# A change to a kernel

A Trainium2 kernel in Tile for eight cores. Each change is traced through the code before it is run; then its result is given, and at the end why.

## The inputs

From the reference program:

~~~python
D_MODEL = 1024
BATCH = 1
SEQ = 512
DEPTH = 1
D_RNN = D_MODEL
RNN_BLOCKS = 8
RNN_BLOCK_W = D_RNN // RNN_BLOCKS
CONV_RNN = 4
RG_LRU_C = 8.0
DIFF_HEADS = 4
DIFF_HEAD_DIM = 64
DIFF_QK = DIFF_HEADS * 2 * DIFF_HEAD_DIM
DIFF_WIDTH = DIFF_HEADS * 2 * DIFF_HEAD_DIM
FOX_HEADS = 8
FOX_HEAD_DIM = 64
FOX_WIDTH = FOX_HEADS * FOX_HEAD_DIM
N_BUCKETS = 32
MAX_EXACT = N_BUCKETS // 2
MAX_DISTANCE = 128
Q_BLOCK = 128
D_FF = ((8 * D_MODEL // 3 + 127) // 128) * 128
CONV_FFN = 3
N_BRANCH = 3
EPS = 1e-6
IN_WIDTHS = (D_RNN, D_RNN, DIFF_QK, DIFF_QK, DIFF_WIDTH, FOX_WIDTH, FOX_WIDTH, FOX_WIDTH, FOX_HEADS, N_BRANCH * D_MODEL)
N_IN = int(sum(IN_WIDTHS))
IN_SPLITS = tuple(int(v) for v in np.cumsum(IN_WIDTHS)[:-1])
kernel_name = "hybrid_rglru_diffattn_fox_gated_trunk"
~~~

The reference program's inputs, by name, type and shape, before any split over the cores:

~~~text
x: bfloat16 [1, 512, 1024]
norm1_g: bfloat16 [1, 1024]
w_in: bfloat16 [1, 1024, 8200]
rnn_conv_w: bfloat16 [1, 4, 1024]
rnn_conv_b: bfloat16 [1, 1024]
rg_w_r: bfloat16 [1, 8, 128, 128]
rg_b_r: bfloat16 [1, 1024]
rg_w_i: bfloat16 [1, 8, 128, 128]
rg_b_i: bfloat16 [1, 1024]
rg_a: bfloat16 [1, 1024]
diff_lq1: bfloat16 [1, 64]
diff_lk1: bfloat16 [1, 64]
diff_lq2: bfloat16 [1, 64]
diff_lk2: bfloat16 [1, 64]
diff_subln_g: bfloat16 [1, 128]
rel_bias: bfloat16 [32, 4]
fox_b_f: bfloat16 [1, 8]
gate_b: bfloat16 [1, 3, 1024]
w_br_rnn: bfloat16 [1, 1024, 1024]
w_br_diff: bfloat16 [1, 512, 1024]
w_br_fox: bfloat16 [1, 512, 1024]
w_out: bfloat16 [1, 1024, 1024]
norm2_g: bfloat16 [1, 1024]
ffn_up: bfloat16 [1, 1024, 5632]
ffn_conv_w: bfloat16 [1, 3, 5632]
ffn_conv_b: bfloat16 [1, 5632]
ffn_down: bfloat16 [1, 2816, 1024]
final_g: bfloat16 [1024]
~~~

## The kernel

This version passes the check below.

~~~python
import math
import numpy as np
import ml_dtypes
import concourse.bass as bass
import concourse.tile as tile
from concourse import mybir
BF = mybir.dt.bfloat16
F32 = mybir.dt.float32
HF = mybir.dt.float16
A = mybir.AluOpType
AF = mybir.ActivationFunctionType
AX = mybir.AxisListType
C8 = ("core_a", "core_b", "hbm")
NEG = -1.0e30
LNEXP = "natural_log_exp_and_others"
TANHEXP = "exp_and_others"
def input_shard_spec():
    return {
        "rnn_conv_w": (None, None, C8),
        "rnn_conv_b": (None, C8),
        "rg_w_r": (None, C8, None, None),
        "rg_b_r": (None, C8),
        "rg_w_i": (None, C8, None, None),
        "rg_b_i": (None, C8),
        "rg_a": (None, C8),
        "rel_bias": (None, ("core_a", "core_b")),
        "fox_b_f": (None, C8),
        "gate_b": (None, None, C8),
        "norm2_g": (None, C8),
        "final_g": (C8,),
        "w_br_rnn": (None, None, C8),
        "w_br_diff": (None, None, C8),
        "w_br_fox": (None, None, C8),
        "w_out": (None, None, C8),
        "ffn_down": (None, None, C8),
    }
def _bucket(n):
    if n < 16:
        return n
    v = 16 + int(np.float32(np.log(np.float32(n) / np.float32(16.0))) / np.float32(math.log(8.0)) * np.float32(16.0))
    return min(v, 31)
def _consts():
    i = np.arange(128)
    ident = (i[:, None] == i[None, :]).astype(np.float32)
    anti = (i[:, None] + i[None, :] == 127).astype(np.float32)
    mask = np.where(i[None, :] > i[:, None], NEG, 0.0).astype(np.float32)
    tri = (i[:, None] <= i[None, :]).astype(np.float32)
    pack = np.concatenate([ident, anti, mask, tri], axis=1).astype(ml_dtypes.bfloat16)
    oh = np.zeros((33, 768), np.float32)
    for y in range(767):
        d = 511 - y
        if d < 0:
            oh[32, y] = 1.0
        else:
            oh[_bucket(d), y] = 1.0
    return pack, oh.astype(ml_dtypes.bfloat16)
def kernel(tc, ins, outs):
    nc = tc.nc
    out = outs[0]
    ins = {k: v[tuple(slice(None) for _ in v.shape)] for k, v in ins.items()}
    pack, oh = _consts()
    pack_d = nc.inline_tensor(pack, name="cpack")
    oh_d = nc.inline_tensor(oh, name="coh")
    u_d = nc.dram_tensor("u_scratch", [1, 768], BF)
    NH = 2
    W = 512 // NH
    TH = 4 // NH
    LAM0 = 0.8 - 0.6 * math.exp(0.0)
    ROWS = [(0, 128), (128, 128), (256, 96)]
    with tc.sbuf_pool(name="const", bufs=1) as cp, tc.sbuf_pool(name="wts", bufs=1) as wp, \
            tc.sbuf_pool(name="act", bufs=1) as ap_, tc.sbuf_pool(name="recv", bufs=1) as rp, \
            tc.sbuf_pool(name="tmp", bufs=2) as tp, tc.psum_pool(name="ps", bufs=1) as pp, \
            tc.manual_schedule(engines={mybir.EngineType.PE, mybir.EngineType.Activation, mybir.EngineType.Pool, mybir.EngineType.DVE}):
        x_t = [ap_.tile([128, 1024], BF, name=f"x_t{t}", tag=f"row{t}") for t in range(4)]
        xs = ins["x"][0].rearrange("(t p) c -> p t c", p=128)
        cpk = cp.tile([128, 4, 128], BF, name="cpk")
        mhalf = cp.tile([128, 8], F32, name="mhalf")
        nc.vector.memset(mhalf[:], -0.5)
        for t in (0, 1, 3):
            nc.sync.dma_start(out=x_t[t][:], in_=xs[:, t, :])
        nc.scalar.dma_start(out=cpk[:], in_=pack_d[:, :].rearrange("p (a b) -> p a b", a=4))
        nc.scalar.dma_start(out=x_t[2][:], in_=xs[:, 2, :])
        nc.scalar.preload_act_table_set(LNEXP)
        relc = cp.tile([33, 1], BF, name="relc")
        nc.vector.memset(relc[32:33, :], NEG)
        nc.sync.dma_start(out=relc[0:32, :], in_=ins["rel_bias"])
        oh_sb = cp.tile([33, 768], BF, name="oh_sb")
        nc.sync.dma_start(out=oh_sb[:], in_=oh_d[:, :])
        NP = 12
        prow = cp.tile([NP, 128], BF, name="prow")
        g1row = cp.tile([8, 128], BF, name="g1row")
        nc.gpsimd.dma_start(out=g1row[:], in_=ins["norm1_g"][0].rearrange("(a b) -> a b", b=128))
        nc.gpsimd.dma_start(out=prow[0:1, :], in_=ins["rg_a"])
        nc.gpsimd.dma_start(out=prow[1:5, :], in_=ins["rnn_conv_w"][0])
        nc.gpsimd.dma_start(out=prow[5:6, :], in_=ins["rnn_conv_b"])
        nc.gpsimd.dma_start(out=prow[6:7, :], in_=ins["rg_b_r"])
        nc.gpsimd.dma_start(out=prow[7:8, :], in_=ins["rg_b_i"])
        nc.gpsimd.dma_start(out=prow[8:11, :], in_=ins["gate_b"][0])
        nc.gpsimd.dma_start(out=prow[11:12, :], in_=ins["diff_subln_g"])
        pid = nc.partition_id()
        BUFS = {"mm": 2, "s": 2, "t": 2, "o": 2}
        def psum(tag, shape=(128, 512), dt=F32):
            return pp.tile(list(shape), dt, name=tag, tag=tag, bufs=BUFS[tag])
        def mm_ps(shape=(128, 512)):
            return psum("mm", shape)
        yr_all = [rp.tile([128, 8, 256], HF, name=f"yr_all{c}") for c in range(2)]
        yd_all = [rp.tile([128, 8, 128], HF, name=f"yd_all{c}") for c in range(2)]
        yf_all = [rp.tile([64, 8, 256], HF, name=f"yf_all{c}") for c in range(2)]
        m_all = [rp.tile([128, 8, W], BF, name=f"m_all{c}") for c in range(NH)]
        x1_all = [rp.tile([128, 8, W], BF, name=f"x1_all{c}") for c in range(NH)]
        ss_all = [rp.tile([128, 8, TH], F32, name=f"ss_all{c}") for c in range(NH)]
        h_all = [[rp.tile([ROWS[j][1], 8, W], BF, name=f"h_all{c}_{j}") for j in range(3)] for c in range(NH)]
        x2_all = [rp.tile([128, 8, 128], BF, name=f"x2_all{t}") for t in range(4)]
        ss3_all = [rp.tile([128, 8, 1], F32, name=f"ss3_all{t}") for t in range(4)]
        shared = [*yr_all, *yd_all, *yf_all, *m_all, *x1_all, *ss_all, *[t for l in h_all for t in l], *x2_all, *ss3_all]
        with tc.collective(replica_groups=[list(range(8))], shared_outs=[t[:] for t in shared], sems=NH * 9 + 8) as cc:
            sem_i = [0]
            def ag(dst, src, pat="R p f -> S p R f"):
                k = sem_i[0]
                sem_i[0] += 1
                inc = cc.remote_dma_broadcast_einops(dst, src, remote_sem=cc.sems[k], repeat=pat)
                cc.wait_inc(cc.sems[k], inc, acquire=[dst])
            ident, anti, maskn, tri = (cpk[:, i, :] for i in range(4))
            w_in = ins["w_in"][0]
            def wslice(dst, src, off, n):
                nc.sync.dma_start(out=dst, in_=src[:, bass.ds(off, n)].rearrange("(k p) c -> p k c", p=128))
            def wtile(name, n=128, tag=None):
                return wp.tile([128, 8, n], BF, name=name, tag=tag or name)
            ident16 = cp.tile([128, 128], HF, name="ident16")
            onesb = cp.tile([128, 128], BF, name="onesb")
            nc.vector.memset(onesb[:], 1.0)
            wz = ap_.tile([128, 512], BF, name="wz", tag="kT")
            nc.vector.memset(wz[:], 0.0)
            onesf = cp.tile([128, 128], F32, name="onesf")
            nc.vector.memset(onesf[:], 1.0)
            ccol = ap_.tile([128, 4, 128], HF, name="ccol")
            nc.vector.memset(ccol[:], 0.0)
            qz = [ap_.tile([128, 256], HF, name=f"qz{c}") for c in range(2)]
            for c in range(2):
                nc.vector.memset(qz[c][:], 0.0)
            xp = ap_.tile([128, 515], HF, name="xp")
            nc.vector.memset(xp[:, 0:3], 0.0)
            qaug = ap_.tile([128, 512], HF, name="qaug")
            kaug = ap_.tile([128, 512], HF, name="kaug")
            nc.vector.memset(qaug[:], 0.0)
            for i in range(3):
                wps = psum("o", (128, 512))
                nc.tensor.matmul(wps[:], lhsT=onesb[:], rhs=wz[:], start=True, stop=True)
            ss = ap_.tile([128, 4], F32, name="ss")
            rstd = ap_.tile([128, 4], F32, name="rstd")
            diag = ap_.tile([128, 4, 128], HF, name="diag")
            hT = [ap_.tile([128, 2, 512], HF, name=f"hT{i}") for i in range(4)]
            rb = ap_.tile([128, 512], HF, name="rb")
            ssb = ap_.tile([128, 4], F32, name="ssb")
            junk = [ap_.tile([128, 1024], BF, name="junk", tag=f"a{k}") for k in ("v", "2")]
            def stat(t):
                nc.scalar.activation(junk[0][:, 0:512], x_t[t][:, 0:512], AF.Square, scale=1.0 / 32, accum_out=ss[:, t:t + 1])
                nc.vector.scalar_tensor_tensor(junk[1][:, 0:512], x_t[t][:, 512:1024], 1.0 / 1024, x_t[t][:, 512:1024], A.mult, A.mult, accum_out=ssb[:, t:t + 1])
            def rstd1(h):
                h2 = slice(2 * h, 2 * h + 2)
                nc.vector.scalar_tensor_tensor(ss[:, h2], ss[:, h2], 1e-6, ssb[:, h2], A.add, A.add)
                nc.gpsimd.tensor_tensor(rstd[:, h2], ss[:, h2], mhalf[:, 0:2], A.pow)
            def mkdiag(t):
                nc.vector.tensor_scalar(diag[:, t, :], ident, rstd[:, t:t + 1], None, A.mult)
            def raw_t(t, pss):
                for kp in range(4):
                    for k2 in range(2):
                        kd = kp * 2 + k2
                        nc.tensor.transpose(pss[kp][:, k2, (t % 2) * 128:(t % 2 + 1) * 128], x_t[t][:, kd * 128:(kd + 1) * 128], ident)
            def raw_evac(hh_, pss, kps):
                for kp in kps:
                    dst = hT[kp][:, :, hh_ * 256:(hh_ + 1) * 256]
                    if kp % 2 == 0:
                        nc.vector.tensor_tensor(dst, pss[kp][:], g1[:, 2 * kp:2 * kp + 2].unsqueeze(2).to_broadcast([128, 2, 256]), A.mult)
                    else:
                        for k2 in range(2):
                            kd = 2 * kp + k2
                            nc.scalar.activation(dst[:, k2, :], pss[kp][:, k2, :], AF.Copy, scale=g1[:, kd:kd + 1])
            g1 = cp.tile([128, 8], F32, name="g1")
            stat(0)
            stat(1)
            rstd1(0)
            h0 = [psum(tag, (128, 2, 256), BF) for tag in ("mm", "s", "mm", "s")]
            raw_t(0, h0)
            gps = psum("t", (128, 8), BF)
            nc.tensor.transpose(gps[:], g1row[:], ident[0:8, 0:8])
            nc.vector.tensor_copy(g1[:], gps[:])
            raw_t(1, h0)
            raw_evac(0, h0, range(4))
            h1 = [psum(tag, (128, 2, 256), BF) for tag in ("t", "t", "o", "o")]
            raw_t(2, h1)
            raw_t(3, h1)
            stat(2)
            raw_evac(1, h1, range(4))
            stat(3)
            u_sb = cp.tile([1, 768], BF, name="u_sb")
            for lo, n in ((0, 512), (512, 256)):
                ups_ = psum("s", (1, n))
                nc.tensor.matmul(ups_[:], lhsT=relc[:], rhs=oh_sb[:, lo:lo + n], start=True, stop=True)
                nc.scalar.activation(u_sb[:, lo:lo + n], ups_[:], AF.Copy)
            def ls_a(e, zz):
                nc.vector.scalar_tensor_tensor(e, zz, -1.0, zz, A.mult, A.min)
                nc.scalar.activation(e, e, AF.Exp)
            def ls_b(e):
                nc.scalar.activation(e, e, AF.Ln, bias=1.0)
            def ls_c(dst, e, zz):
                nc.vector.scalar_tensor_tensor(dst, zz, 0.0, e, A.min, A.subtract)
            pps = psum("t", (128, NP), BF)
            nc.tensor.transpose(pps[:], prow[:], ident[0:NP, 0:NP])
            pc = cp.tile([128, NP], F32, name="pc")
            nc.vector.tensor_copy(pc[:], pps[:])
            cw, cb = pc[:, 1:5], pc[:, 5:6]
            nc.vector.tensor_copy(ident16[:], ident)
            ident16 = ident16[:]
            mkdiag(0)
            mkdiag(1)
            rstd1(1)
            lnh = cp.tile([128, 1], F32, name="lnh")
            nc.gpsimd.memset(lnh[:], math.log(0.5))
            cdiag = cp.tile([128, 4, 128], HF, name="cdiag")
            for j in range(4):
                nc.vector.tensor_scalar(cdiag[:, j, :], ident, cw[:, j:j + 1], None, A.mult)
            z = ap_.tile([128, 4], F32, name="z")
            lsa = cp.tile([128, 1], F32, name="lsa")
            lse1 = cp.tile([128, 1], F32, name="lse1")
            ls_a(lse1[:], pc[:, 0:1])
            ls_b(lse1[:])
            mkdiag(2)
            mkdiag(3)
            pch = cp.tile([128, 5], F32, name="pch")
            nc.vector.tensor_scalar(pch[:], pc[:, 6:11], 0.5, None, A.mult)
            sgl = cp.tile([128, 1], F32, name="sgl")
            nc.vector.tensor_scalar(sgl[:], pc[:, 11:12], 1.0 - LAM0, None, A.mult)
            ls_c(lsa[:], lse1[:], pc[:, 0:1])
            sp4 = cp.tile([128, 2], F32, name="sp4")
            nc.vector.tensor_scalar(sp4[:, 0:1], lsa[:], 4.0, None, A.mult)
            nc.vector.tensor_scalar(sp4[:, 1:2], lsa[:], 8.0, None, A.mult)
            w_xr, w_v, w_dk, w_dq, w_fqk, w_gr = wtile("w_xr"), wtile("w_v", 193), wtile("w_dk"), wtile("w_dq"), wtile("w_fqk"), wtile("w_gr")
            w_g = wp.tile([128, 8, 3, 128], BF, name="w_g")
            wslice(w_xr[:], w_in, pid * 128, 128)
            wslice(w_v[:, :, 192:193], w_in, pid + 5120, 1)
            wslice(w_v[:, :, 0:128], w_in, (pid // 2) * 128 + 3072, 128)
            wslice(w_v[:, :, 128:192], w_in, pid * 64 + 4608, 64)
            bf_c = cp.tile([128, 1], BF, name="bf_c")
            nc.sync.dma_start(out=bf_c[:], in_=ins["fox_b_f"].to_broadcast([128, 1]))
            wslice(w_dk[:], w_in, (pid // 2) * 128 + 2560, 128)
            wr = wp.tile([128, 2, 128], BF, name="wr")
            nc.sync.dma_start(out=wr[:, 0, :], in_=ins["rg_w_r"][0, 0])
            nc.sync.dma_start(out=wr[:, 1, :], in_=ins["rg_w_i"][0, 0])
            wslice(w_dq[:], w_in, (pid // 2) * 128 + 2048, 128)
            nc.sync.dma_start(out=u_d[:, :], in_=u_sb[:])
            fprow = cp.tile([4, 2, 352], BF, name="fprow")
            nc.sync.dma_start(out=fprow[0:3], in_=ins["ffn_conv_w"][0].rearrange("j (g c) -> j g c", g=2)[:, :, bass.ds(pid * 352, 352)])
            nc.sync.dma_start(out=fprow[3:4], in_=ins["ffn_conv_b"].rearrange("j (g c) -> j g c", g=2)[:, :, bass.ds(pid * 352, 352)])
            prow2 = cp.tile([2, 128], BF, name="prow2")
            nc.sync.dma_start(out=prow2[0:1, :], in_=ins["norm2_g"])
            nc.sync.dma_start(out=prow2[1:2, :], in_=ins["final_g"].unsqueeze(0))
            wslice(w_fqk[:, :, 0:64], w_in, pid * 64 + 3584, 64)
            wslice(w_fqk[:, :, 64:128], w_in, pid * 64 + 4096, 64)
            hank = cp.tile([128, 512], BF, name="hank")
            hsrc = u_d[0, bass.ds(128 - (pid % 2) * 128, 640)]
            nc.sync.dma_start(out=hank[:], in_=bass.AP(hsrc.tensor, hsrc.offset, [[1, 128], [1, 512]]))
            wslice(w_gr[:], w_in, pid * 128 + 1024, 128)
            for b in range(3):
                wslice(w_g[:, :, b, :], w_in, pid * 128 + (5128 + 1024 * b), 128)
            lqk = cp.tile([128, 4, 64], BF, name="lqk")
            for i, n in enumerate(("diff_lq1", "diff_lk1", "diff_lq2", "diff_lk2")):
                nc.gpsimd.dma_start(out=lqk[:, i, :], in_=ins[n].to_broadcast([128, 64]))
            nc.gpsimd.memset(qaug[64:65, :], -1.0)
            nc.gpsimd.memset(qaug[96:97, :], -1.0)
            trif = cp.tile([128, 128], F32, name="trif")
            nc.gpsimd.tensor_copy(trif[:], tri)
            ups = [ap_.tile([128, 2, 514], HF, name=f"up{j}") for j in range(3)]
            for u in ups:
                nc.gpsimd.memset(u[:, :, 0:2], 0.0)
            def proj(w, ps, ks=range(8), rhs=None):
                for kd in ks:
                    nc.tensor.matmul(ps, lhsT=w[:, kd, :], rhs=(hn(kd) if rhs is None else rhs(kd)), start=(kd == 0), stop=(kd == 7))
            hN = [ap_.tile([128, 2, 512], HF, name=f"hN{i}", tag=f"row{i}") for i in range(4)]
            def norm_h(i):
                nc.vector.tensor_tensor(hN[i][:], hT[i][:], rb[:].unsqueeze(1).to_broadcast([128, 2, 512]), A.mult)
            def hn(kd, sl=slice(None)):
                return hN[kd // 2][:, kd % 2, sl]
            vv = ap_.tile([128, 4, 192], HF, name="vv")
            def vproj(t, tag):
                ps = psum(tag, (128, 193))
                for kd in range(8):
                    nc.tensor.matmul(ps[:], lhsT=hT[kd // 2][:, kd % 2, t * 128:(t + 1) * 128], rhs=w_v[:, kd, :], start=(kd == 0), stop=(kd == 7))
                return ps
            def v_evac(t, ps):
                nc.scalar.activation(vv[:, t, :], ps[:, 0:192], AF.Copy, scale=rstd[:, t:t + 1])
            def z_evac(t, ps):
                nc.vector.scalar_tensor_tensor(z[:, t:t + 1], ps[:, 192:193], rstd[:, t:t + 1], bf_c[:, 0:1], A.mult, A.add)
            fpc = cp.tile([128, 6, 4], F32, name="fpc")
            fdiag = ap_.tile([128, 3, 3, 128], HF, name="fdiag")
            pc2 = cp.tile([128, 2], F32, name="pc2")
            g2c, fgc = pc2[:, 0:1], pc2[:, 1:2]
            gd = cp.tile([128, 128], BF, name="gd")
            def prep_ffn():
                p2s = psum("s", (128, 2), BF)
                nc.tensor.transpose(p2s[:], prow2[:], ident[0:2, 0:2])
                nc.vector.tensor_copy(pc2[:], p2s[:])
                fps = psum("s", (128, 6, 4), BF)
                for g in range(2):
                    for j, (o_, n) in enumerate(ROWS):
                        nc.tensor.transpose(fps[0:n, g * 3 + j, :], fprow[:, g, o_:o_ + n], ident[0:4, 0:4])
                nc.gpsimd.memset(fpc[:], 0.0)
                for g in range(2):
                    nc.vector.tensor_copy(fpc[:, 3 * g:3 * g + 2, :], fps[:, 3 * g:3 * g + 2, :])
                    nc.vector.tensor_copy(fpc[0:96, 3 * g + 2, :], fps[0:96, 3 * g + 2, :])
                for j in range(3):
                    for i in range(3):
                        nc.gpsimd.tensor_scalar(fdiag[:, j, i, :], ident, fpc[:, j, i:i + 1], None, A.mult)
            def prep_fg():
                nc.gpsimd.tensor_scalar(gd[:], ident, fgc, None, A.mult)
            xr_ps = mm_ps()
            proj(w_xr, xr_ps[:], rhs=lambda kd: hT[kd // 2][:, kd % 2, :])
            v0 = vproj(0, "s")
            v_evac(0, v0)
            rps_ = psum("o")
            for t in range(4):
                nc.tensor.matmul(rps_[:, t * 128:(t + 1) * 128], lhsT=onesb[:], rhs=diag[:, t, :], start=True, stop=True)
            nc.vector.tensor_copy(rb[:], rps_[:])
            nc.vector.tensor_tensor(xp[:, 3:515], xr_ps[:], rb[:], A.mult)
            z_evac(0, v0)
            v1 = vproj(1, "t")
            v_evac(1, v1)
            z_evac(1, v1)
            nc.scalar.preload_act_table_set(TANHEXP)
            norm_h(0)
            v2 = vproj(2, "s")
            v_evac(2, v2)
            z_evac(2, v2)
            ps = mm_ps()
            for j in range(4):
                nc.tensor.matmul(ps[:], lhsT=cdiag[:, j, :], rhs=xp[:, j:j + 512], start=(j == 0), stop=(j == 3))
            xcb = ap_.tile([128, 512], HF, name="xcb")
            nc.scalar.activation(xcb[:], ps[:], AF.Identity, bias=cb)
            norm_h(1)
            v3 = vproj(3, "t")
            z_evac(3, v3)
            lsg = ap_.tile([128, 4], F32, name="lsg")
            lse4 = ap_.tile([128, 4], F32, name="lse4")
            nc.vector.scalar_tensor_tensor(lse4[:], z[:], -1.0, z[:], A.mult, A.min)
            norm_h(2)
            tri_t = []
            for i in range(2):
                ps = psum("o")
                nc.tensor.matmul(ps[:], lhsT=wr[:, i, :], rhs=xcb[:], start=True, stop=True)
                tt = ap_.tile([128, 512], F32, name=f"tgate{i}", tag=f"tgate{i}")
                nc.scalar.activation(tt[:], ps[:], AF.Tanh, scale=0.5, bias=pch[:, i:i + 1])
                tri_t.append(tt)
            tr, ti = tri_t
            v_evac(3, v3)
            nc.scalar.preload_act_table_set(LNEXP)
            av = ap_.tile([128, 512], F32, name="av", tag="av")
            a2 = ap_.tile([128, 512], F32, name="a2", tag="a2")
            nc.scalar.activation(lse4[:], lse4[:], AF.Exp)
            nc.scalar.activation(lse4[:], lse4[:], AF.Ln, bias=1.0)
            nc.scalar.activation(a2[:], tr[:], AF.Exp, scale=sp4[:, 1:2], bias=sp4[:, 1:2])
            norm_h(3)
            kT = ap_.tile([128, 512], HF, name="kT", tag="kT")
            ps = mm_ps()
            proj(w_dk, ps[:], rhs=lambda kd: hT[kd // 2][:, kd % 2, :])
            nc.vector.tensor_tensor(kT[:], ps[:], rb[:], A.mult)
            ls_c(lsg[:], lse4[:], z[:])
            nc.vector.tensor_scalar(a2[:], a2[:], 1.0 - 2.0 ** -24, None, A.min)
            ps = mm_ps((128, 256))
            half_pe = pid % 2
            proj(w_dq, ps[:], rhs=lambda kd: hn(kd).rearrange("p (a b i) -> p a b i", a=2, b=2)[:, :, bass.ds(half_pe, 1), :].rearrange("p a b i -> p a (b i)"))
            nc.vector.tensor_scalar(qz[0][0:64, :], ps[0:64, :], 0.125, None, A.mult)
            nc.scalar.activation(qz[1][64:128, :], ps[64:128, :], AF.Copy, scale=0.125)
            cps = psum("t", (128, 4))
            nc.tensor.matmul(cps[:], lhsT=trif[:], rhs=lsg[:], start=True, stop=False)
            for t in range(3):
                nc.tensor.matmul(cps[:, t + 1:4], lhsT=onesf[:], rhs=lsg[:, t:t + 1].to_broadcast([128, 3 - t]), start=False, stop=(t == 2))
            nc.vector.tensor_copy(ccol[:, :, 64:65], cps[:].unsqueeze(2))
            nc.vector.tensor_tensor(ccol[:, :, 96:97], cps[:].unsqueeze(2), ccol[:, :, 64:65], A.subtract)
            def unit_s(L, score):
                s = psum("s", (128, L))
                score(s)
                nm = tp.tile([128, 1], F32, name="nm", bufs=4)
                nc.vector.tensor_reduce(nm[:], s[:], AX.X, A.max, negate=True)
                p = tp.tile([128, 512], HF, name="p", bufs=4)
                l = tp.tile([128, 1], F32, name="l", bufs=4)
                nc.scalar.activation(p[:, 0:L], s[:], AF.Exp, bias=nm[:], accum_out=l[:])
                return p, l
            def unit_r(u):
                rl = tp.tile([128, 1], F32, name="rl", bufs=4)
                nc.vector.reciprocal(rl[:], u[1][:])
                return u[0], rl
            def unit_t(L, p, rhs, dt, act):
                pt_ps = psum("t", (128, L), dt)
                for b in range(L // 128):
                    if dt == HF:
                        nc.tensor.transpose(pt_ps[:, b * 128:(b + 1) * 128], p[:, b * 128:(b + 1) * 128], rhs)
                    else:
                        nc.tensor.matmul(pt_ps[:, b * 128:(b + 1) * 128], lhsT=p[:, b * 128:(b + 1) * 128], rhs=rhs, start=True, stop=True)
                pt = tp.tile([128, 512], HF, name="pt", bufs=3)
                if act:
                    nc.scalar.activation(pt[:, 0:L], pt_ps[:], AF.Copy)
                else:
                    nc.vector.tensor_copy(pt[:, 0:L], pt_ps[:])
                return pt
            def d_s(a, c):
                L = 256 if a == 0 else 512
                off = 256 if a == 0 else 0
                def score(s):
                    nc.tensor.matmul(s[:], lhsT=qz[c][:, a * 128:(a + 1) * 128], rhs=kT[:, 0:L], start=True, stop=False)
                    nc.tensor.matmul(s[:], lhsT=anti, rhs=hank[:, off:off + L], start=False, stop=True)
                return unit_s(L, score)
            def d_t(a, u):
                return unit_t(256 if a == 0 else 512, u[0], ident16, HF, False)
            def pv(o, pt, vcols, nb, swap=False):
                for b in range(nb):
                    x_, y_ = pt[:, b * 128:(b + 1) * 128], vv[:, b, vcols]
                    nc.tensor.matmul(o, lhsT=y_ if swap else x_, rhs=x_ if swap else y_, start=(b == 0), stop=(b == nb - 1))
            yd = [ap_.tile([128, 128], HF, name=f"yd{c}") for c in range(2)]
            def d_pv1(a, u, pt):
                o = psum("o", (128, 128))
                pv(o[:], pt, slice(0, 128), 2 + 2 * a)
                rc = tp.tile([128, 1], F32, name="rc")
                nc.vector.tensor_tensor(rc[:], u[1][:], lam[:], A.mult)
                o1 = tp.tile([128, 128], F32, name="o1")
                nc.vector.tensor_scalar(o1[:], o[:], rc[:], None, A.mult)
                return o1
            def d_pv0(a, u, pt, o1):
                o = psum("o", (128, 128))
                pv(o[:], pt, slice(0, 128), 2 + 2 * a)
                od = tp.tile([128, 128], F32, name="od")
                nc.vector.scalar_tensor_tensor(od[:], o[:], u[1][:], o1[:], A.mult, A.subtract)
                return od
            def d_sq(od):
                sso = tp.tile([128, 1], F32, name="sso")
                oj = tp.tile([128, 128], F32, name="oj")
                nc.scalar.activation(oj[:], od[:], AF.Square, scale=1.0 / math.sqrt(128.0), accum_out=sso[:])
                return sso
            def d_rs(sso):
                nc.vector.tensor_scalar(sso[:], sso[:], 1e-6, None, A.add)
                rso = tp.tile([128, 1], F32, name="rso")
                nc.gpsimd.tensor_tensor(rso[:], sso[:], mhalf[:, 0:1], A.pow)
                return rso
            def d_on(od, rso):
                on = tp.tile([128, 128], HF, name="on")
                nc.vector.tensor_scalar(on[:], od[:], rso[:], None, A.mult)
                return on
            def d_out(a, on):
                tps = psum("t", (128, 128), HF)
                nc.tensor.transpose(tps[:], on[:], ident16)
                nc.vector.tensor_scalar(yd[a][:], tps[:], sgl[:], None, A.mult)
                ag(yd_all[a][:], yd[a][:])
            yf = [ap_.tile([64, 256], HF, name=f"yf{c}") for c in range(2)]
            def f_s(i):
                L = 128 * (i + 1)
                def score(s):
                    nc.tensor.matmul(s[:], lhsT=qaug[:, i * 128:(i + 1) * 128], rhs=kaug[:, 0:L], start=True, stop=False)
                    nc.tensor.matmul(s[:, L - 128:L], lhsT=ident, rhs=maskn, start=False, stop=True)
                return unit_s(L, score)
            def f_r(u):
                p, rl = unit_r(u)
                dg = tp.tile([128, 128], HF, name="dgf", bufs=2)
                nc.vector.tensor_scalar(dg[:], ident, rl[:], None, A.mult)
                return p, dg
            def f_t(i, u):
                return unit_t(128 * (i + 1), u[0], u[1][:], F32, True)
            def f_pv(i, pt):
                o = psum("o", (64, 128))
                pv(o[:], pt, slice(128, 192), i + 1, swap=True)
                nc.vector.tensor_copy(yf[i // 2][:, (i % 2) * 128:(i % 2 + 1) * 128], o[:])
                if i % 2 == 1:
                    ag(yf_all[i // 2][:], yf[i // 2][:])
            tg = [ap_.tile([128, 512], HF, name=f"tg{b}") for b in range(3)]
            def gate(b, c):
                cs = slice(c * W, (c + 1) * W)
                ps = mm_ps((128, W))
                proj(w_g[:, :, b, :], ps[:], rhs=lambda kd: hn(kd, cs))
                nc.scalar.activation(tg[b][:, cs], ps[:], AF.Tanh, scale=0.5, bias=pch[:, 2 + b:3 + b])
            hr = ap_.tile([128, 512], F32, name="hr")
            gx = ap_.tile([128, 512], F32, name="gx", tag="tgate0")
            gs = ap_.tile([128, 512], F32, name="gs", tag="tgate1")
            def rnn_proj(c):
                cs = slice(c * W, (c + 1) * W)
                ps = mm_ps((128, W))
                proj(w_gr, ps[:], rhs=lambda kd: hn(kd, cs))
                nc.scalar.activation(gx[:, cs], ps[:], AF.Copy)
                nc.scalar.activation(gs[:, cs], gx[:, cs], AF.Square, scale=math.sqrt(0.044715))
            def rnn_g1(c):
                cs = slice(c * W, (c + 1) * W)
                nc.vector.scalar_tensor_tensor(gs[:, cs], gs[:, cs], 1.0, gx[:, cs], A.add, A.mult)
            def rnn_tanh(c):
                cs = slice(c * W, (c + 1) * W)
                nc.scalar.activation(gs[:, cs], gs[:, cs], AF.Tanh, scale=math.sqrt(2.0 / math.pi))
                nc.gpsimd.tensor_scalar(gs[:, cs], gs[:, cs], 1.0, None, A.add)
                nc.gpsimd.tensor_tensor(gs[:, cs], gs[:, cs], gx[:, cs], A.mult)
            def rnn_scan(c):
                cs = slice(c * W, (c + 1) * W)
                nc.vector.tensor_tensor_scan(hr[:, cs], av[:, cs], ix[:, cs], 0.0 if c == 0 else hr[:, c * W - 1:c * W], A.mult, A.add)
            def rnn_out(c):
                cs = slice(c * W, (c + 1) * W)
                yr = ap_.tile([128, W], HF, name=f"yr{c}")
                nc.vector.scalar_tensor_tensor(yr[:], gs[:, cs], 0.5, hr[:, cs], A.mult, A.mult)
                ag(yr_all[c][:], yr[:])
            w_brd = wp.tile([128, 4, 128], BF, name="w_brd")
            nc.sync.dma_start(out=w_brd[:], in_=ins["w_br_diff"][0].rearrange("(k p) c -> p k c", p=128))
            w_brr = wtile("w_brr", tag="w_xr")
            nc.sync.dma_start(out=w_brr[:], in_=ins["w_br_rnn"][0].rearrange("(k p) c -> p k c", p=128))
            w_brf = wp.tile([64, 8, 128], BF, name="w_brf")
            nc.sync.dma_start(out=w_brf[:], in_=ins["w_br_fox"][0].rearrange("(k p) c -> p k c", p=64))
            w_o = wtile("w_o", tag="w_dk")
            nc.sync.dma_start(out=w_o[:], in_=ins["w_out"][0].rearrange("(k p) c -> p k c", p=128))
            xo_sb = ap_.tile([128, 4, 128], BF, name="xo_sb")
            nc.sync.dma_start(out=xo_sb[:], in_=ins["x"][0][:, bass.ds(pid * 128, 128)].rearrange("(t p) c -> p t c", p=128))
            w_up = wp.tile([128, 8, 2, 352], BF, name="w_up")
            for g in range(2):
                wslice(w_up[:, :, g, :], ins["ffn_up"][0], pid * 352 + 2816 * g, 352)
            w_dn = wp.tile([128, 8, 3, 128], BF, name="w_dn")
            dn = ins["ffn_down"][0].rearrange("(r q) c -> q r c", q=352)
            for j, (o_, n) in enumerate(ROWS):
                nc.sync.dma_start(out=w_dn[0:n, :, j, :], in_=dn[o_:o_ + n])
            xoT = ap_.tile([128, 512], BF, name="xoT")
            fgb = cp.tile([128, 128], F32, name="fgb")
            def prep_xo():
                tps = psum("t", (128, 512), BF)
                for t in range(4):
                    nc.tensor.transpose(tps[:, t * 128:(t + 1) * 128], xo_sb[:, t, :], ident)
                nc.vector.tensor_copy(xoT[:], tps[:])
            def prep_fgb():
                gps = psum("s", (128, 128))
                nc.tensor.matmul(gps[:], lhsT=onesb[:], rhs=gd[:], start=True, stop=True)
                nc.vector.tensor_copy(fgb[:], gps[:])
            ydv = [y[:].rearrange("p (h b) i -> p h b i", b=2) for y in yd_all]
            bm = {}
            def branches_a(c):
                cs = slice(c * W, (c + 1) * W)
                ps0 = mm_ps((128, W))
                for h in range(4):
                    nc.tensor.matmul(ps0[:], lhsT=w_brd[:, h, :], rhs=ydv[c][:, h], start=(h == 0), stop=(h == 3))
                m0 = ap_.tile([128, W], HF, name=f"m0_{c}")
                nc.vector.scalar_tensor_tensor(m0[:], tg[1][:, cs], 1.0, ps0[:], A.add, A.mult)
                ps1 = mm_ps((128, W))
                for r in range(8):
                    nc.tensor.matmul(ps1[:], lhsT=w_brr[:, r, :], rhs=yr_all[c][:, r, :], start=(r == 0), stop=(r == 7))
                m1 = ap_.tile([128, W], HF, name=f"m1_{c}")
                nc.vector.scalar_tensor_tensor(m1[:], tg[0][:, cs], 1.0, ps1[:], A.add, A.mult)
                nc.vector.tensor_tensor(m0[:], m0[:], m1[:], A.add)
                bm[c] = (m0, m1)
            def branches_b(c):
                cs = slice(c * W, (c + 1) * W)
                m0, m1 = bm[c]
                ps2 = mm_ps((128, W))
                for r in range(8):
                    nc.tensor.matmul(ps2[:], lhsT=w_brf[:, r, :], rhs=yf_all[c][:, r, :], start=(r == 0), stop=(r == 7))
                nc.vector.scalar_tensor_tensor(m1[:], tg[2][:, cs], 1.0, ps2[:], A.add, A.mult)
                mb = ap_.tile([128, W], BF, name=f"mb{c}")
                nc.vector.tensor_tensor(mb[:], m0[:], m1[:], A.add)
                ag(m_all[c][:], mb[:])
            x1n = ap_.tile([128, 4, 128], F32, name="x1n", tag="tgate0")
            x1_ = [None] * NH
            def x1_send(c):
                cs = slice(c * W, (c + 1) * W)
                ps = psum("o", (128, W))
                for r in range(8):
                    nc.tensor.matmul(ps[:], lhsT=w_o[:, r, :], rhs=m_all[c][:, r, :], start=(r == 0), stop=(r == 7))
                x1 = ap_.tile([128, W], F32, name=f"x1_{c}", tag=f"mw0_{c}")
                nc.vector.scalar_tensor_tensor(x1[:], ps[:], 0.5, xoT[:, cs], A.mult, A.add)
                x1b = ap_.tile([128, W], BF, name=f"x1b{c}")
                nc.vector.tensor_scalar(x1b[:], x1[:], g2c, None, A.mult)
                ag(x1_all[c][:], x1b[:])
                x1s = ap_.tile([128, W], HF, name=f"x1s{c}")
                nc.scalar.activation(x1s[:], x1[:], AF.Square)
                x1_[c] = x1
                return x1s
            def ss_send(c, x1s):
                sps = psum("o", (128, TH))
                for t in range(TH):
                    nc.tensor.matmul(sps[:, t:t + 1], lhsT=x1s[:, t * 128:(t + 1) * 128], rhs=onesb[:, 0:1], start=True, stop=True)
                ssp = ap_.tile([128, TH], F32, name=f"ssp{c}")
                nc.vector.tensor_copy(ssp[:], sps[:])
                ag(ss_all[c][:], ssp[:])
            x1h_ = [None] * NH
            def x1_half(c):
                x1h_[c] = ap_.tile([128, W], HF, name=f"x1h{c}")
                nc.gpsimd.tensor_copy(x1h_[c][:], x1_[c][:])
            def x1_nat(c):
                x1h = x1h_[c]
                tps = psum("t", (128, W), HF)
                for t in range(TH):
                    nc.tensor.transpose(tps[:, t * 128:(t + 1) * 128], x1h[:, t * 128:(t + 1) * 128], ident16)
                nc.scalar.activation(x1n[:, c * TH:(c + 1) * TH, :].rearrange("p t c -> p (t c)"), tps[:], AF.Copy)
            rsb = [None] * NH
            dgs = [None] * NH
            def rstd2_a(c):
                ss2 = ap_.tile([128, TH], F32, name=f"ss2_{c}")
                nc.vector.tensor_reduce(ss2[:], ss_all[c][:].rearrange("p r t -> p t r"), AX.X, A.add)
                nc.vector.tensor_scalar(ss2[:], ss2[:], 1.0 / 1024, 1e-6, A.mult, A.add)
                rs2 = ap_.tile([128, TH], F32, name=f"rs2_{c}")
                nc.gpsimd.tensor_tensor(rs2[:], ss2[:], mhalf[:, 0:TH], A.pow)
                dgs[c] = []
                for t in range(TH):
                    dg = tp.tile([128, 128], HF, name="dg", bufs=4)
                    nc.vector.tensor_scalar(dg[:], ident, rs2[:, t:t + 1], None, A.mult)
                    dgs[c].append(dg)
            def rstd2_b(c):
                rps = psum("o", (128, W))
                for t in range(TH):
                    nc.tensor.matmul(rps[:, t * 128:(t + 1) * 128], lhsT=onesb[:], rhs=dgs[c][t][:], start=True, stop=True)
                r_ = ap_.tile([128, W], F32, name=f"rsb{c}", tag=f"mw1_{c}")
                nc.scalar.activation(r_[:], rps[:], AF.Copy)
                rsb[c] = r_
            def up_mm(c, j, gs_=(0, 1), ps=None):
                o_, n = ROWS[j]
                ps = ps if ps is not None else mm_ps((128, 2, W))
                for g in gs_:
                    for kd in range(8):
                        nc.tensor.matmul(ps[0:n, g, :], lhsT=w_up[:, kd, g, o_:o_ + n], rhs=x1_all[c][:, kd, :], start=(kd == 0), stop=(kd == 7))
                return ps
            def up_evac(c, j, ps):
                n, b = ROWS[j][1], c * W
                nc.vector.tensor_tensor(ups[j][0:n, :, 2 + b:2 + b + W], ps[0:n], rsb[c][0:n, :].unsqueeze(1).to_broadcast([n, 2, W]), A.mult)
            def taps(c, j):
                n, b = ROWS[j][1], c * W
                u, k = ups[j], 3 + j
                uv = tp.tile([128, W], HF, name="uv", bufs=3)
                nc.scalar.activation(uv[0:n, :], u[0:n, 1, 2 + b:2 + b + W], AF.Identity, scale=fpc[0:n, k, 2:3], bias=fpc[0:n, k, 3:4])
                nc.vector.scalar_tensor_tensor(uv[0:n, :], u[0:n, 1, 1 + b:1 + b + W], fpc[0:n, k, 1:2], uv[0:n, :], A.mult, A.add)
                nc.vector.scalar_tensor_tensor(uv[0:n, :], u[0:n, 1, b:b + W], fpc[0:n, k, 0:1], uv[0:n, :], A.mult, A.add)
                return uv
            def conv(c, j):
                n, b = ROWS[j][1], c * W
                u = ups[j]
                cps_ = psum("s", (128, W))
                for i in range(3):
                    nc.tensor.matmul(cps_[0:n, :], lhsT=fdiag[0:n, j, i, 0:n], rhs=u[0:n, 0, b + i:b + i + W], start=(i == 0), stop=(i == 2))
                ug = tp.tile([128, W], HF, name="ug", bufs=3)
                nc.scalar.activation(ug[0:n, :], cps_[0:n, :], AF.Gelu_apprx_tanh, bias=fpc[0:n, j, 3:4])
                return ug
            def hsend(c, j, ug, uv):
                n = ROWS[j][1]
                hh = ap_.tile([n, W], BF, name=f"hh{c}{j}")
                nc.vector.tensor_tensor(hh[:], ug[0:n, :], uv[0:n, :], A.mult)
                ag(h_all[c][j][:], hh[:])
            dps = [[None] * TH for _ in range(NH)]
            def down(c, j, ts=None):
                for t in (range(TH) if ts is None else ts):
                    if j == 0:
                        dps[c][t] = psum("to"[c], (128, 128))
                    for r in range(8):
                        nc.tensor.matmul(dps[c][t][:], lhsT=h_all[c][j][:, r, t * 128:(t + 1) * 128], rhs=w_dn[0:ROWS[j][1], r, j, :],
                                         start=(j == 0 and r == 0), stop=(j == 2 and r == 7))
            def x2_send(c, t):
                g = c * TH + t
                x2 = ap_.tile([128, 128], F32, name=f"x2_{g}", tag=f"x2_{g}")
                nc.vector.tensor_tensor(x2[:], dps[c][t][:], x1n[:, g, :], A.add)
                x2b = ap_.tile([128, 128], BF, name=f"x2b{g}")
                ss3 = ap_.tile([128, 1], F32, name=f"ss3_{g}")
                j2 = tp.tile([128, 128], F32, name="j2", tag="oj")
                nc.vector.tensor_tensor(x2b[:], x2[:], fgb[:], A.mult)
                nc.scalar.activation(j2[:], x2[:], AF.Square, scale=1.0 / 32, accum_out=ss3[:])
                ag(x2_all[g][:], x2b[:])
                ag(ss3_all[g][:], ss3[:])
            def final(g):
                ss4 = ap_.tile([128, 1], F32, name=f"ss4_{g}")
                nc.vector.tensor_reduce(ss4[:], ss3_all[g][:], AX.XY, A.add)
                nc.vector.tensor_scalar(ss4[:], ss4[:], 1e-6, None, A.add)
                rs4 = ap_.tile([128, 1], F32, name=f"rs4_{g}")
                nc.gpsimd.tensor_tensor(rs4[:], ss4[:], mhalf[:, 0:1], A.pow)
                of_ = ap_.tile([128, 8, 128], BF, name=f"of{g}", tag=f"row{g}")
                nc.vector.tensor_scalar(of_[:], x2_all[g][:, :, 0:128], rs4[:], None, A.mult)
                nc.sync.dma_start(out=out[0, g * 128:(g + 1) * 128, :], in_=of_[:].rearrange("p r c -> p (r c)"))
            lprod = cp.tile([128, 2, 64], F32, name="lprod")
            nc.vector.tensor_tensor(lprod[:], lqk[:, 0:4:2, :], lqk[:, 1:4:2, :], A.mult)
            lsum = cp.tile([128, 2], F32, name="lsum")
            nc.vector.tensor_reduce(lsum[:], lprod[:], AX.X, A.add)
            uA1 = d_s(0, 1)
            uA0 = d_s(0, 0)
            nc.scalar.activation(a2[:], a2[:], AF.Ln, scale=-1.0, bias=1.0)
            nc.scalar.activation(a2[:], a2[:], AF.Exp, scale=0.5, bias=lnh[:])
            nc.scalar.activation(av[:], tr[:], AF.Exp, scale=sp4[:, 0:1], bias=sp4[:, 0:1])
            lexp = cp.tile([128, 2], F32, name="lexp")
            nc.scalar.activation(lexp[:], lsum[:], AF.Exp)
            fq_ps = mm_ps()
            proj(w_fqk, fq_ps[:])
            ix = ap_.tile([128, 512], F32, name="ix")
            nc.vector.scalar_tensor_tensor(ix[:], ti[:], 1.0, xcb[:], A.add, A.mult)
            uA1 = unit_r(uA1)
            uA0 = unit_r(uA0)
            cck = psum("o")
            for t in range(4):
                nc.tensor.matmul(cck[:, t * 128:(t + 1) * 128], lhsT=ccol[:, t, :], rhs=ident16, start=True, stop=True)
            nc.scalar.preload_act_table_set(TANHEXP)
            nc.scalar.activation(kaug[64:128, :], cck[64:128, :], AF.Copy)
            ptA1 = d_t(0, uA1)
            ptA0 = d_t(0, uA0)
            rnn_proj(0)
            nc.vector.tensor_scalar(qaug[0:64, :], fq_ps[0:64, :], 0.125, None, A.mult)
            nc.vector.tensor_copy(kaug[0:64, :], fq_ps[64:128, :])
            prep_ffn()
            prep_fg()
            lam = cp.tile([128, 1], F32, name="lam")
            nc.vector.tensor_tensor(lam[:], lexp[:, 0:1], lexp[:, 1:2], A.subtract)
            nc.vector.tensor_scalar(lam[:], lam[:], LAM0, None, A.add)
            o1A = d_pv1(0, uA1, ptA1)
            odA = d_pv0(0, uA0, ptA0, o1A)
            ssA = d_sq(odA)
            nc.vector.tensor_tensor(ix[:], a2[:], ix[:], A.mult)
            rsA = d_rs(ssA)
            rnn_g1(0)
            rnn_tanh(0)
            gate(1, 0)
            uF0 = f_s(0)
            uF1 = f_s(1)
            onA = d_on(odA, rsA)
            rnn_scan(0)
            gate(0, 0)
            d_out(0, onA)
            rnn_out(0)
            uF0 = f_r(uF0)
            uF1 = f_r(uF1)
            gate(2, 0)
            rnn_proj(1)
            ptF0 = f_t(0, uF0)
            ptF1 = f_t(1, uF1)
            uB1 = d_s(1, 1)
            uB0 = d_s(1, 0)
            f_pv(0, ptF0)
            f_pv(1, ptF1)
            rnn_g1(1)
            rnn_scan(1)
            rnn_tanh(1)
            uB1 = unit_r(uB1)
            uB0 = unit_r(uB0)
            gate(0, 1)
            ptB1 = d_t(1, uB1)
            ptB0 = d_t(1, uB0)
            uF2 = f_s(2)
            uF3 = f_s(3)
            o1B = d_pv1(1, uB1, ptB1)
            odB = d_pv0(1, uB0, ptB0, o1B)
            ssB = d_sq(odB)
            rsB = d_rs(ssB)
            rnn_out(1)
            branches_a(0)
            uF2 = f_r(uF2)
            uF3 = f_r(uF3)
            onB = d_on(odB, rsB)
            branches_b(0)
            d_out(1, onB)
            ptF2 = f_t(2, uF2)
            ptF3 = f_t(3, uF3)
            gate(1, 1)
            f_pv(2, ptF2)
            f_pv(3, ptF3)
            prep_xo()
            gate(2, 1)
            prep_fgb()
            gdum = cp.tile([128, 1], F32, name="gdum")
            nc.scalar.activation(gdum[:], mhalf[:, 0:1], AF.Gelu_apprx_tanh)
            s0 = x1_send(0)
            x1_half(0)
            branches_a(1)
            ss_send(0, s0)
            branches_b(1)
            rstd2_a(0)
            x1_nat(0)
            u00 = up_mm(0, 0)
            rstd2_b(0)
            up_evac(0, 0, u00)
            v00 = taps(0, 0)
            u01 = up_mm(0, 1, (0,))
            s1 = x1_send(1)
            up_mm(0, 1, (1,), u01)
            x1_half(1)
            up_evac(0, 1, u01)
            g00 = conv(0, 0)
            ss_send(1, s1)
            hsend(0, 0, g00, v00)
            v01 = taps(0, 1)
            u02 = up_mm(0, 2)
            up_evac(0, 2, u02)
            x1_nat(1)
            g01 = conv(0, 1)
            hsend(0, 1, g01, v01)
            rstd2_a(1)
            v02 = taps(0, 2)
            u10 = up_mm(1, 0)
            g02 = conv(0, 2)
            rstd2_b(1)
            up_evac(1, 0, u10)
            hsend(0, 2, g02, v02)
            v10 = taps(1, 0)
            u11 = up_mm(1, 1)
            up_evac(1, 1, u11)
            g10 = conv(1, 0)
            hsend(1, 0, g10, v10)
            v11 = taps(1, 1)
            u12 = up_mm(1, 2)
            up_evac(1, 2, u12)
            g11 = conv(1, 1)
            hsend(1, 1, g11, v11)
            v12 = taps(1, 2)
            down(0, 0)
            g12 = conv(1, 2)
            hsend(1, 2, g12, v12)
            down(0, 1)
            down(0, 2)
            x2_send(0, 0)
            x2_send(0, 1)
            down(1, 0)
            down(1, 1)
            final(0)
            down(1, 2, (0,))
            x2_send(1, 0)
            down(1, 2, (1,))
            x2_send(1, 1)
            final(1)
            final(2)
            final(3)
~~~

## The check

Each version is built for the chip and then run in the instruction-level simulator with its race detector on. The run must end, and the outputs must be finite and agree with the reference within bounds. A version can fail by a data race, a semaphore race, a deadlock, NaN or inf, wrong values, a read of memory that it has not written, or a refusal by the build. The simulator fills memory that was never written with NaN and refuses most reads of bytes that still belong to an earlier tile. Tile gives a tile its slot at its first write; tiles of one tag take their slots in the order in which the code first writes them, while other ready work may be reordered; a deadlock over slots is found when the kernel is built. The race detector takes semaphore waits and drains, with what follows from them, as order. Queue order serves between TensorE's matmuls and transposes, except in the row-tile case below; on another engine it does not order a compute instruction's write after an earlier compute instruction's read, whatever the distance. It also counts as data races, when nothing orders them, two engines on one PSUM bank and 32-partition quadrant, reads included; two matmuls from different row tiles of one tiling mode into one bank and quadrant; and two Pool instructions in which different Q7 cores both read or both write the same 16 partitions, the cores being counted from each operand's start partition. A wait on an engine's compute instruction covers its earlier compute instructions. Most reads of SBUF or PSUM bytes last written under another tensor's name are refused, padding included.

## Change 1, to the kernel above

~~~diff
--- before.py
+++ after.py
@@ -353,6 +353,8 @@
             tr, ti = tri_t
             v_evac(3, v3)
             nc.scalar.preload_act_table_set(LNEXP)
+            prep_ffn()
+            prep_fg()
             av = ap_.tile([128, 512], F32, name="av", tag="av")
             a2 = ap_.tile([128, 512], F32, name="a2", tag="a2")
             nc.scalar.activation(lse4[:], lse4[:], AF.Exp)
@@ -364,16 +366,16 @@
             proj(w_dk, ps[:], rhs=lambda kd: hT[kd // 2][:, kd % 2, :])
             nc.vector.tensor_tensor(kT[:], ps[:], rb[:], A.mult)
             ls_c(lsg[:], lse4[:], z[:])
-            nc.vector.tensor_scalar(a2[:], a2[:], 1.0 - 2.0 ** -24, None, A.min)
             ps = mm_ps((128, 256))
             half_pe = pid % 2
             proj(w_dq, ps[:], rhs=lambda kd: hn(kd).rearrange("p (a b i) -> p a b i", a=2, b=2)[:, :, bass.ds(half_pe, 1), :].rearrange("p a b i -> p a (b i)"))
+            nc.vector.tensor_scalar(qz[1][64:128, :], ps[64:128, :], 0.125, None, A.mult)
             nc.vector.tensor_scalar(qz[0][0:64, :], ps[0:64, :], 0.125, None, A.mult)
-            nc.scalar.activation(qz[1][64:128, :], ps[64:128, :], AF.Copy, scale=0.125)
             cps = psum("t", (128, 4))
             nc.tensor.matmul(cps[:], lhsT=trif[:], rhs=lsg[:], start=True, stop=False)
             for t in range(3):
                 nc.tensor.matmul(cps[:, t + 1:4], lhsT=onesf[:], rhs=lsg[:, t:t + 1].to_broadcast([128, 3 - t]), start=False, stop=(t == 2))
+            nc.vector.tensor_scalar(a2[:], a2[:], 1.0 - 2.0 ** -24, None, A.min)
             nc.vector.tensor_copy(ccol[:, :, 64:65], cps[:].unsqueeze(2))
             nc.vector.tensor_tensor(ccol[:, :, 96:97], cps[:].unsqueeze(2), ccol[:, :, 64:65], A.subtract)
             def unit_s(L, score):
@@ -483,6 +485,8 @@
                 ps = mm_ps((128, W))
                 proj(w_gr, ps[:], rhs=lambda kd: hn(kd, cs))
                 nc.scalar.activation(gx[:, cs], ps[:], AF.Copy)
+            def rnn_sq(c):
+                cs = slice(c * W, (c + 1) * W)
                 nc.scalar.activation(gs[:, cs], gx[:, cs], AF.Square, scale=math.sqrt(0.044715))
             def rnn_g1(c):
                 cs = slice(c * W, (c + 1) * W)
@@ -671,53 +675,53 @@
             nc.vector.tensor_tensor(lprod[:], lqk[:, 0:4:2, :], lqk[:, 1:4:2, :], A.mult)
             lsum = cp.tile([128, 2], F32, name="lsum")
             nc.vector.tensor_reduce(lsum[:], lprod[:], AX.X, A.add)
+            rnn_proj(0)
+            nc.scalar.activation(a2[:], a2[:], AF.Ln, scale=-1.0, bias=1.0)
             uA1 = d_s(0, 1)
+            nc.scalar.activation(a2[:], a2[:], AF.Exp, scale=0.5, bias=lnh[:])
             uA0 = d_s(0, 0)
-            nc.scalar.activation(a2[:], a2[:], AF.Ln, scale=-1.0, bias=1.0)
-            nc.scalar.activation(a2[:], a2[:], AF.Exp, scale=0.5, bias=lnh[:])
+            cck = psum("o")
+            for t in range(4):
+                nc.tensor.matmul(cck[:, t * 128:(t + 1) * 128], lhsT=ccol[:, t, :], rhs=ident16, start=True, stop=True)
             nc.scalar.activation(av[:], tr[:], AF.Exp, scale=sp4[:, 0:1], bias=sp4[:, 0:1])
             lexp = cp.tile([128, 2], F32, name="lexp")
             nc.scalar.activation(lexp[:], lsum[:], AF.Exp)
+            nc.scalar.preload_act_table_set(TANHEXP)
+            nc.scalar.activation(kaug[64:128, :], cck[64:128, :], AF.Copy)
+            rnn_sq(0)
             fq_ps = mm_ps()
             proj(w_fqk, fq_ps[:])
             ix = ap_.tile([128, 512], F32, name="ix")
             nc.vector.scalar_tensor_tensor(ix[:], ti[:], 1.0, xcb[:], A.add, A.mult)
             uA1 = unit_r(uA1)
             uA0 = unit_r(uA0)
-            cck = psum("o")
-            for t in range(4):
-                nc.tensor.matmul(cck[:, t * 128:(t + 1) * 128], lhsT=ccol[:, t, :], rhs=ident16, start=True, stop=True)
-            nc.scalar.preload_act_table_set(TANHEXP)
-            nc.scalar.activation(kaug[64:128, :], cck[64:128, :], AF.Copy)
+            nc.vector.tensor_tensor(ix[:], a2[:], ix[:], A.mult)
             ptA1 = d_t(0, uA1)
             ptA0 = d_t(0, uA0)
-            rnn_proj(0)
+            gate(1, 0)
             nc.vector.tensor_scalar(qaug[0:64, :], fq_ps[0:64, :], 0.125, None, A.mult)
             nc.vector.tensor_copy(kaug[0:64, :], fq_ps[64:128, :])
-            prep_ffn()
-            prep_fg()
             lam = cp.tile([128, 1], F32, name="lam")
             nc.vector.tensor_tensor(lam[:], lexp[:, 0:1], lexp[:, 1:2], A.subtract)
             nc.vector.tensor_scalar(lam[:], lam[:], LAM0, None, A.add)
             o1A = d_pv1(0, uA1, ptA1)
             odA = d_pv0(0, uA0, ptA0, o1A)
             ssA = d_sq(odA)
-            nc.vector.tensor_tensor(ix[:], a2[:], ix[:], A.mult)
-            rsA = d_rs(ssA)
             rnn_g1(0)
             rnn_tanh(0)
-            gate(1, 0)
+            rsA = d_rs(ssA)
+            gate(0, 0)
             uF0 = f_s(0)
             uF1 = f_s(1)
+            rnn_scan(0)
             onA = d_on(odA, rsA)
-            rnn_scan(0)
-            gate(0, 0)
+            gate(2, 0)
             d_out(0, onA)
             rnn_out(0)
             uF0 = f_r(uF0)
             uF1 = f_r(uF1)
-            gate(2, 0)
             rnn_proj(1)
+            rnn_sq(1)
             ptF0 = f_t(0, uF0)
             ptF1 = f_t(1, uF1)
             uB1 = d_s(1, 1)
~~~

### Trace

1. Hunks in order.
 - `prep_ffn()`/`prep_fg()` move up to just after the LNEXP preload: PSUM tag `s` (two tiles), `fpc`, `pc2`, `fdiag`, `gd`.
 - The `a2` min moves below the `cps` matmuls. The `qz[1]` evacuation moves from ACT to DVE.
 - `rnn_proj` loses its Square, which becomes `rnn_sq`: `gx` (tag `tgate0`) and `gs` (tag `tgate1`).
 - The main sequence is reordered: `rnn_proj(0)` comes before the `a2` Ln and `uA1`, `cck` (tag `o`) moves up, the `ix` multiply moves up, gates 1/0/2 move, and `rsA` falls behind `rnn_tanh(0)`.

2. Early `prep_ffn`. Are its inputs written by then? `prow2`, `fprow` are filled by sync DMAs printed well before it, and those need only `u_sb` and HBM. Tag `s` holds two slots: the previous users are `v0` and `v2`, read by `v_evac`/`z_evac` 0 and 2, all printed before the call. `p2s` and `fps` take those slots, and their readers are `tensor_copy` calls inside the function. The next `s` tile is `uA1`'s score, later on PE. The partial rows of `fps` are read only as `fps[0:96, 3 * g + 2, :]`, so no unwritten PSUM is read. `fdiag` and `gd` are Pool work from SBUF operands, with no PSUM. This closes.

3. `qz[1]` on DVE. One PSUM input `ps[64:128]`, fp32, output HF in SBUF on the same partitions: legal. Both `qz` writes are now on one engine, reading one bank in sequence after `proj(w_dq)`. The zero memset of `qz[c]` was also on DVE, far earlier, and Tile tracks that overlap. Closed.

4. The `a2` min on DVE. Its input is the ACT Exp of `tr` with `sp4[:, 1:2]`; its consumer is the Ln after `rnn_proj(0)`. It is still printed before the Ln, so values keep.

5. `rnn_proj(0)`. The lines are `gx = ap_.tile(..., tag="tgate0")` and `nc.scalar.activation(gx[:, cs], ps[:], AF.Copy)`. `ap_` has `bufs=1`, so `tgate0` is one slot. Who held it before? The loop `tt = ap_.tile([128, 512], F32, name=f"tgate{i}", tag=f"tgate{i}")` gives i=0 to `tr`, i=1 to `ti`. So `gx`'s first write must await the last access to `tr`.

6. Readers of `tr`: first `activation(a2[:], tr[:], AF.Exp, scale=sp4[:, 1:2] ...)`, before the main sequence; second `activation(av[:], tr[:], AF.Exp, scale=sp4[:, 0:1] ...)`. Where is the second now? The new order on ACT is:
 - `gx[:, 0:256]` Copy (from `rnn_proj(0)`)
 - `a2` Ln
 - `uA1` Exp
 - `a2` Exp
 - `uA0` Exp
 - `av` Exp, reading `tr`

 In the old text the `av` Exp preceded `rnn_proj(0)`, so the slot came free first. Now the Copy precedes it.

7. Could the scheduler place the `av` Exp first? `tc.manual_schedule(engines={... Activation ...})` lists ACT, so its printed order is kept. Could `gx` get another slot? Tag `tgate0` has one, and no line of the diff changes the tag. Could `tr` be released early? The release depends on all accessors of the tile, the `av` Exp among them. So the Copy waits for `tr`'s release, the release waits for the `av` Exp, and that Exp stands behind the Copy on the same ACT queue. A cycle with one engine in it, independent of timing.

8. `gs` on `tgate1`. `rnn_sq(0)` writes it on ACT; `ti`'s last reader is the DVE `scalar_tensor_tensor(ix[:], ti[:], 1.0, xcb[:] ...)`, printed after. Does that close a second cycle? DVE before it has only the score maxima, `lprod`/`lsum` and earlier work, needing PE and ACT items ahead of `rnn_sq(0)`. So the ACT wait would be met by a different engine; no cycle here, apart from the one above.

9. Remaining places. `cck` on `o`: two slots, previous users `rps_` and the two `wr` gate tiles, all evacuated earlier; its ACT Copy is printed before `o1A`. `mm`: `rnn_proj(0)`'s tile is followed by `fq_ps`, then `gate(1, 0)` reuses the slot of the first, whose reader is the `gx` Copy; `gate(0, 0)` reuses `fq_ps` after both DVE evacuations. `rsA` behind `rnn_tanh(0)` on Pool: the Pool operations wait on the ACT Tanh, which needs `rnn_g1(0)` on DVE, printed before. `onA` follows `rsA`. These bring no cycle.

10. Weighing. The one fault found is the slot cycle on `tgate0`, certain under the fixed ACT order and met while slots are allotted at build, before any data moves. The forecast is a deadlock reported by the build.

Verdict before the run: it deadlocks (chance of passing: 3 in 100).

### Result

The version deadlocked.

~~~text
concourse.bass_interp.DeadlockException: Deadlock detected!
Tile gx_528 (needed by I-563, InstActivation from kernel.py::487) is waiting for a slot of tag 'tgate0' of pool 'act' (bufs=1); all of that tag's slots are held by tgate0_450.
If the tiles on a line above must be live at the same time, raise bufs= for their tag or give some of them another tag.
Core 0, ins I-564, InstActivation from kernel.py::679 deadlocked waiting for instruction I-563, InstActivation from kernel.py::487 to start in instruction I-564
Core 0, ins I-572, InstActivation from kernel.py::388 deadlocked waiting for instruction I-564, InstActivation from kernel.py::679 to start in instruction I-572
Core 0, ins I-573, InstActivation from kernel.py::681 deadlocked waiting for instruction I-564, InstActivation from kernel.py::679 to complete in instruction I-573
Core 0, ins I-573, InstActivation from kernel.py::681 deadlocked waiting for instruction I-572, InstActivation from kernel.py::388 to start in instruction I-573
Core 0, ins I-581, InstActivation from kernel.py::388 deadlocked waiting for instruction I-573, InstActivation from kernel.py::681 to start in instruction I-581
Core 0, ins I-581, InstActivation from kernel.py::388 deadlocked waiting for instruction I-572, InstActivation from kernel.py::388 to start in instruction I-581
Core 0, ins I-587, InstActivation from kernel.py::686 deadlocked waiting for instruction I-581, InstActivation from kernel.py::388 to start in instruction I-587
Core 0, ins I-589, InstActivation from kernel.py::688 deadlocked waiting for instruction I-587, InstActivation from kernel.py::686 to start in instruction I-589
Core 0, ins I-590, InstLoadActFuncSet from kernel.py::689 deadlocked waiting for instruction I-589, InstActivation from kernel.py::688 to start in instruction I-590
Core 0, ins I-591, InstActivation from kernel.py::690 deadlocked waiting for instruction I-590
~~~

## Trying a fix

Steps 5 to 7 of the trace found it: `gx_528`, first written by I-563 at line 487, waits for `tgate0_450`, which is `tr`; I-564 at line 679 is the `a2` Ln queued behind. The repair must put the `av` Exp before `rnn_proj(0)`, which keeps the early projection.

~~~diff
--- before.py
+++ after.py
@@ -676,4 +676,5 @@
             lsum = cp.tile([128, 2], F32, name="lsum")
             nc.vector.tensor_reduce(lsum[:], lprod[:], AX.X, A.add)
+            nc.scalar.activation(av[:], tr[:], AF.Exp, scale=sp4[:, 0:1], bias=sp4[:, 0:1])
             rnn_proj(0)
             nc.scalar.activation(a2[:], a2[:], AF.Ln, scale=-1.0, bias=1.0)
@@ -684,5 +685,4 @@
             for t in range(4):
                 nc.tensor.matmul(cck[:, t * 128:(t + 1) * 128], lhsT=ccol[:, t, :], rhs=ident16, start=True, stop=True)
-            nc.scalar.activation(av[:], tr[:], AF.Exp, scale=sp4[:, 0:1], bias=sp4[:, 0:1])
             lexp = cp.tile([128, 2], F32, name="lexp")
             nc.scalar.activation(lexp[:], lsum[:], AF.Exp)
~~~

The last reader of `tr` now precedes the `gx` Copy on ACT, so `tgate0` comes free. `av` needs only `tr` and `sp4`, and `LNEXP` is still loaded. The hidden risk is `tgate1`: `rnn_sq(0)` waits for the DVE read of `ti`, whose predecessors need PE work and ACT work ahead of it. PSUM tags `s`, `o` and `mm` have their earlier readers printed first. No space is added, so a pass is likely. Chance of passing: 91 in 100.

The patched version passed the check.

The pass confirms that printing the `av` Exp ahead of `rnn_proj(0)` frees `tgate0`, and that `gs` on `tgate1` closes no second cycle; the patched version was not run on a chip. The patch cures the fault without added waits. It gives up only the late place of the `av` Exp: the Copy into `gx`, the `a2` Ln and both score Exps now stand behind it on ACT. The early `rnn_proj(0)` stays. Moving the Exp is not the only repair, as the word "must" above has it: the message also names another tag for one of the tiles.

## Why change 1 failed

The deciding rule comes from the code and the message: ACT is listed in `tc.manual_schedule`, so its order stays as printed, and a tile under a `bufs=1` tag waits for the earlier tile's last accessor. Before the change the `av` Exp was printed ahead of `rnn_proj(0)`, so the wait of the first write of `gx` for the last read of `tr` could be met; the change put that read behind the write on the same queue.

On a chip. The build stops while the instructions are being ordered, so no program exists and nothing reaches a chip.

The trace in hindsight. The forecast was right, and by the true cause. Steps 5 to 7 decided it, and the six-entry ACT order in step 6 agrees with the order of the ids in the message.

The result settles step 7's reading that ACT keeps its printed order and that the slot is not released early. Step 8's claim that `gs` on `tgate1` makes no second cycle was not reached in the failing version, since the build stops at `gx`. The patched version leaves `gs` on that tag and passes, which bears the claim out. Its pass also supports steps 2 to 4 and 9, whose edits it keeps.

To carry over. When a change moves a tile's first write earlier on an engine kept in printed order, check that no access to the tile before it in a `bufs=1` tag stands behind that write on the same engine, or depends on work that does. An access printed later on another engine is harmless if it needs nothing behind the write, as the DVE read of `ti` shows.
